# A change to a kernel

A Trainium2 kernel in Tile. Each change is traced through the code before it is run; then its result is given, and at the end why.

## The inputs

From the reference program:

~~~python
D_MODEL = 1024
BATCH = 1
SEQ = 512
DEPTH = 2
N_MIXERS = 2
N_GLA = (DEPTH + 1) // 2
N_NSA = DEPTH // 2
NORM_EPS = 1e-6
ROPE_THETA = 10000.0
NEG = -1e30
BIG = 1e9
GLA_HEADS = 4
GLA_DK = D_MODEL // 2 // GLA_HEADS
GLA_DV = D_MODEL // GLA_HEADS
GLA_QK = GLA_HEADS * GLA_DK
GLA_V = GLA_HEADS * GLA_DV
GLA_GATE_RANK = 16
GLA_GATE_NORMALIZER = 16.0
GLA_CHUNK = 64
GLA_IN = 2 * GLA_QK + GLA_V + GLA_GATE_RANK + GLA_V
NSA_HEADS = 16
NSA_GROUPS = 4
NSA_HPG = NSA_HEADS // NSA_GROUPS
NSA_DH = D_MODEL // NSA_HEADS
NSA_Q = NSA_HEADS * NSA_DH
NSA_KV = NSA_GROUPS * NSA_DH
CMP_BLOCK = 32
CMP_STRIDE = 16
CMP_HIDDEN = 256
SEL_BLOCK = 64
SEL_TOP = 16
WINDOW = 512
Q_BLOCK = 64
NSA_IN = NSA_Q + 6 * NSA_KV + 3 * NSA_HEADS + NSA_Q
DEPTH_2 = 1
N_HEADS = 16
HEAD_DIM = D_MODEL // N_HEADS
D_ATTN = N_HEADS * HEAD_DIM
BLOCK_Q = 128
SB_SCALE = HEAD_DIM ** -0.5
POOL_WINDOWS = (2, 4, 8, 16)
N_POOL_GROUPS = len(POOL_WINDOWS)
D_POOL = D_MODEL
IN_COLS = sum(SPLITS)
def setup_inputs(seed=0):
    out = dict(first_inputs(seed))
    for name, value in second_inputs(seed + 1).items():
        if name != "x":
            out[name + "_2"] = value
    return out
def setup_inputs(seed=0):
    import zlib
    import numpy as np
    out = dict(_drawn_inputs(seed))
    spreads = {}
    factors = {'gla_b_gk': 7.328,
     'nsa_b_gate': 8.0,
     'nsa_pe_k': 8.0,
     'nsa_pe_v': 2.81,
     'norm_gain_2': 8.0,
     'b_ada_2': 8.0,
     'pool_scale_2': 8.0}
    for name, (base, spread) in spreads.items():
        noise = np.random.default_rng([zlib.crc32(name.encode()), seed]).standard_normal(out[name].shape)
        drawn = base * np.exp(spread * noise) if base else spread * noise
        out[name] = __import__('jax').numpy.asarray(drawn.astype(out[name].dtype))
    for name, factor in factors.items():
        out[name] = (out[name] * factor).astype(out[name].dtype)
    return out
~~~

## The kernel

This version passes the check below. Parts that the changes do not touch are left out, as marked.

~~~python
import math
from contextlib import ExitStack
import numpy as np
import concourse.bass as bass
import concourse.tile as tile
from concourse import mybir
from concourse.masks import make_identity
from concourse._compat import with_exitstack
F32 = mybir.dt.float32
F32R = mybir.dt.float32r
BF16 = mybir.dt.bfloat16
I32 = mybir.dt.int32
# ... lines 13 to 15 left out
P = 128
T = 512
D = 1024
KC = D // P
NB = T // P
# ... lines 21 to 37 left out
def sb_steps(at=(2, 2, 2, 4)):
    seq = [("w", 0, 0)]
    for g in range(4):
        for n, step in enumerate((None, ("w", g, 1), ("pv", g, 0), ("w", g + 1, 0), ("pv", g, 1))):
            if step and step[1] < 4:
                seq.append(step)
            for pos, (kind, gg) in zip(at, (("q", g + 1), ("k", g + 1), ("v", g + 1), ("za", g))):
                if pos == n and gg < 4 and (kind, gg) != ("v", 1):
                    seq.append((kind, gg))
# ... lines 47 to 52 stand in the diff
_n = 0
for _name, _w in (("pre0", 8), ("post0", 8), ("pre1", 8), ("post1", 8), ("gain2", 8), ("pscale", 8),
                  ("fgain", 8), ("bada", 24), ("bgk", 4), ("hnorm", 2), ("inv", 1)):
# ... lines 56 to 59 left out
def tile_kernel(ctx, tc, xT, pos, vecs, w_gla, w_glr, w_gk, w_gla_out, w_nsa, w_tok, w_nsa_out, b_gate,
                pe_k, pe_v, ck1, cv1, ck2, cv2, cvec, w_ada, w_in2, pool_w, w_ba, w_bb, w_o2, out, dbg=None):
    nc = tc.nc
    V, S, G, TE = nc.vector, nc.scalar, nc.gpsimd, nc.tensor
    cp = ctx.enter_context(tc.tile_pool(name="consts", bufs=1))
    wp = ctx.enter_context(tc.tile_pool(name="weights", bufs=2))
    dp = ctx.enter_context(tc.tile_pool(name="dram", bufs=1, space=bass.MemoryType.DRAM))
    ps = ctx.enter_context(tc.tile_pool(name="psum", bufs=2, space=bass.MemoryType.PSUM))
    def f32(ap):
        return ap.bitcast(F32)
# ... lines 70 to 72 left out
        if dbg is not None and name in dbg:
# ... lines 74 to 78 left out
    def load_x(c, t0):
        nc.sync.dma_start(x[:, c:c + 2, t0:t0 + 256], xT[:, c:c + 2, t0:t0 + 256])
    def vc(name, i=0):
        o = VEC[name][0] + i
        return vec[:, o:o + 1]
    ones = cp.tile([P, P], F32, name="ones")
    V.memset(ones, 1.0)
    ident = cp.tile([P, P], F32, name="ident")
    make_identity(nc, ident)
    ident_b = cp.tile([P, P], BF16, name="ident_b")
    V.tensor_copy(ident_b, ident)
    neg = cp.tile([P, P], BF16, name="neg")
    negs = cp.tile([P, P], BF16, name="negs")
    for t_, base in ((neg, 0), (negs, -1)):
        G.memset(t_, 0.0)
        G.affine_select(t_, t_, pattern=[[-1, P]], compare_op=ALU.is_ge, fill=NEG, base=base,
                        channel_multiplier=1)
# ... lines 96 to 99 left out
    def load_unit(src, u, n=256, pool=None):
        hi = (pool or wp).tile([P, KC, n], F32R, tag="wh", name="w_hi")
        lo = (pool or wp).tile([P, KC, n], F32R, tag="wl", name="w_lo")
        h = n // 2
        for j in range(2):
            raw = wp.tile([P, KC, h], F32, tag="wr", name="w_raw", bufs=2)
            nc.sync.dma_start(raw, src[2 * u + j])
            s = slice(j * h, j * h + h)
            S.copy(hi[:, :, s], raw)
# ... lines 109 to 119 stand in the diff
    for o_, w_ in ((28, w_bb), (24, w_ba)):
# ... lines 121 to 140 stand in the diff
        wh, wl = unit
        s = slice(j * P, j * P + m)
        ts = slice(t0, t0 + tn)
        for k in range(KC):
# ... lines 145 to 148 left out
        wh, wl = unit
# ... lines 150 to 155 left out
        ts = slice(t0, t0 + tn)
# ... lines 157 to 174 left out
        V.tensor_scalar(t.bitcast(I32), v.bitcast(I32), 1, None, op0=ALU.logical_shift_right)
        V.tensor_scalar(y.bitcast(I32), t.bitcast(I32), -1, 0x5F3759DF, op0=ALU.mult, op1=ALU.add)
        V.tensor_scalar(h, v, -0.5, None, op0=ALU.mult)
        for _ in range(3):
# ... lines 179 to 182 left out
    class Squares:
# ... lines 184 to 187 left out
        def add(self, c, src, **kw):
            if c == 0:
                S.activation(self.acc, src, AF.Square, **kw)
                return
            q = npl.tile([P, 256], F32, tag="sq" + self.tag, name="sq", bufs=2)
# ... lines 193 to 206 stand in the diff
            TE.matmul(r[:, b * P:(b + 1) * P], ones, d, start=True, stop=True)
        return r[:, :256]
    def split_h(c, ts, tmp):
        S.copy(hH[:, c, ts], tmp)
# ... lines 211 to 215 left out
    rT = cp.tile([P, T], F32, name="rT")
# ... lines 217 to 220 left out
    def reload(pool, src, c, ts):
        r = pool.tile([P, 2, 256], F32, tag="xr", name="xr", bufs=2)
        nc.sync.dma_start(r, src[:, c:c + 2, ts])
        return r
    def boundary(wsrc, gain, xsrc, gain2, mods=None, keep=None):
        for t0 in HALVES:
# ... lines 227 to 237 stand in the diff
                    sq.add(m, p[:, :256])
                    S.activation(x[:, m, ts], p[:, :256], AF.Copy, scale=vc(gain, m))
            def post(t0, sq):
                ts = slice(t0, t0 + 256)
# ... lines 242 to 284 left out
    def rope_tables(after):
        with tc.tile_pool(name="rope", bufs=1) as rp:
# ... lines 287 to 333 left out
    with tc.tile_pool(name="gla", bufs=1) as gp:
        w_hi = wp.tile([P, KC, 272], F32R, tag="wh", name="w_hi")
# ... lines 336 to 353 stand in the diff
        wgk = gp.tile([16, 512], F32, name="wgk")
        nc.sync.dma_start(wgk, w_gk)
        keep = gp.tile([P, 8, 64], F32, name="keep")
        G.memset(keep, 1.0)
        G.memset(keep[:, :, 0:1], 0.0)
        glrT = gp.tile([16, T], F32, name="glrT")
        GV = [gp.tile([P, NB, 256], F32, tag="gv", name="gv", bufs=2) for h in range(2)]
        uvs.append(unit(w_gla, 4))
        for c in range(0, KC, 2):
# ... lines 363 to 369 stand in the diff
                V.tensor_scalar(gv[:, tb], pv[:, :256], rc[:, tb:tb + 1], None, op0=ALU.mult)
# ... lines 371 to 377 stand in the diff
            ts = slice(t0, t0 + 256)
            if t0:
                sq = Squares("x")
                for c in range(KC):
                    scaled_split(c, ts, vc("pre0", c))
                for c in range(KC):
                    sq.add(c, x[:, c, ts])
            gla_v(0, uvs[0], GV[0], (t0 // P, t0 // P + 1), lambda: row_scales(t0, sq))
# ... lines 386 to 392 stand in the diff
            S.activation(e1, e1, AF.Exp, scale=-1.0)
            S.activation(e1, e1, AF.Ln, bias=1.0)
            ls = gp.tile([P, T], F32, tag="ls", name="ls", bufs=2)
            V.tensor_scalar(ls, pu, vc("bgk", h), 0.0, op0=ALU.add, op1=ALU.min)
            V.tensor_sub(ls, ls, e1)
# ... lines 398 to 403 left out
        def gla_q(h, uq):
            b = B[h]
# ... lines 406 to 412 stand in the diff
                                   op1=ALU.mult)
            dec = gp.tile([P, NB, 2], F32, tag="dec", name="dec", bufs=2)
            S.activation(dec.rearrange("p a b -> p (a b)"), b[:, :, 63], AF.Exp, scale=1.0 / 16)
            qi = gp.tile([P, NB, 2, 64], F32, tag="qi", name="qi", bufs=2)
            G.tensor_copy(qi[:, :, 0], qe[:, :, 0])
# ... lines 418 to 421 left out
        def gla_k(h, uk, dec):
            b = B[h]
            ex2 = gp.tile([P, T], F32, tag="ex", name="ex2", bufs=2)
            S.activation(ex2, b.rearrange("p c i -> p (c i)"), AF.Exp, scale=-1.0 / 16)
            G.tensor_mul(ex2, ex2, rT)
            ex3 = gp.tile([P, 8, 64], F32, tag="ex3", name="ex3", bufs=2)
            V.tensor_sub(ex3, b[:, :, 63:64].to_broadcast([P, 8, 64]), b)
# ... lines 429 to 435 stand in the diff
            kb = gp.tile([P, NB, 2, 64], F32, tag="kb", name="kb", bufs=2)
            V.tensor_mul(ke.rearrange("p a b i -> p (a b i)"), pk, ex2)
            V.tensor_mul(kd.rearrange("p a b i -> p (a b i)"), pk, ex3f)
            G.tensor_copy(kb[:, :, 1], kd[:, :, 1])
            V.tensor_mul(kb[:, :, 0], kd[:, :, 0], dec[:, :, 1:2].to_broadcast([P, NB, 64]))
            return ke, kd, kb
# ... lines 442 to 448 stand in the diff
            qe, qi, dec, db = HQ[h]
            ke, kd, kb = HK[h]
            St = gp.tile([P, 256], F32, tag="St", name="St", bufs=2)
# ... lines 452 to 458 stand in the diff
                aT = gp.tile([P, P], F32, tag="aT", name="aT", bufs=2)
                G.memset(aT[64:128, 0:64], 0.0)
                V.tensor_copy(aT[0:64], pa[0:64, 0:128])
# ... lines 462 to 468 stand in the diff
                scr = gp.tile([P, 256], F32, tag="scr", name="scr", bufs=2)
# ... lines 470 to 480 stand in the diff
                        V.tensor_copy(Sn, pst[:, :256])
                    else:
                        V.scalar_tensor_tensor(Sn, St, db[:, a:a + 1], pst[:, :256], op0=ALU.mult, op1=ALU.add)
                    St = Sn
            V.tensor_scalar(ss, ss, 1.0 / 256, EPS, op0=ALU.mult, op1=ALU.add)
            y = rsqrt(ss[:], NB)
            for a in range(NB):
                G.tensor_scalar(on[:, a], on[:, a], y[:, a:a + 1], 0.0, op0=ALU.mult, op1=ALU.add)
            ON[h] = on
        def gla_gate(h):
            on = ON[h]
# ... lines 492 to 498 stand in the diff
                V.scalar_tensor_tensor(gz[:, c], pt, vc("hnorm", j), gz[:, c], op0=ALU.mult, op1=ALU.mult)
        adas = ExitStack()
        steps = ada_steps(adas.enter_context(tc.tile_pool(name="ada", bufs=1)), gz[:, 3, T - 1:T])
        def ada(n):
            for _ in range(n):
                next(steps, None)
        HQ, HK = {}, {}
# ... lines 506 to 541 left out
    with tc.tile_pool(name="nsa", bufs=1) as gp:
# ... lines 543 to 546 left out
        G.affine_select(cmask, cmask, pattern=[[P, NB], [-16, 32]], compare_op=ALU.is_ge, fill=NEG, base=-31,
                        channel_multiplier=1)
        rv = gp.tile([P, 1], F32, name="rv")
        G.memset(rv, 1.0)
        G.affine_select(rv, rv, pattern=[[0, 1]], compare_op=ALU.is_ge, fill=0.0, base=-31, channel_multiplier=1)
# ... lines 552 to 555 left out
        G.memset(vcm, 0.0)
        gates = gp.tile([P, NB, 48], F32, name="gates")
        og = x
# ... lines 559 to 565 stand in the diff
                rest()
            for i, (_, tb, p, _) in enumerate(jobs):
                u = i // 2
                nv = 280 if u == 0 else 232
                V.tensor_scalar(vv[:, tb, u * 280:u * 280 + nv], p[:, :nv], rc[:, tb:tb + 1], None, op0=ALU.mult)
# ... lines 571 to 577 left out
        def rope(p1, p2):
# ... lines 579 to 583 left out
            V.tensor_mul(tm2, p1, sinT)
            V.tensor_mul(tm, p2, sinT)
            V.tensor_mul(r2, p2, cosT)
            V.tensor_sub(r1, r1, tm)
# ... lines 588 to 602 stand in the diff
            def load_w1(src, m):
                t_ = xp.tile([P, 16, P], F32, tag="cw1", name="cw1", bufs=2)
                nc.sync.dma_start(t_, src[m])
                return t_
            w1k = [load_w1(ck1, m) for m in range(2)]
            STK = []
            for which, ped in enumerate((pe_k, pe_v)):
                st = xp.tile([P, 4, T], F32, tag="cst", name="cst", bufs=2)
                if which == 0:
                    r1, r2 = rope_unit(4)
                    for g in range(4):
                        for i, t_ in enumerate((r1, r2)):
                            nc.sync.dma_start(st[32 * i:32 * i + 32, g], t_[32 * g:32 * g + 32])
# ... lines 616 to 622 stand in the diff
                pe = xp.tile([P, 16], F32, tag="pe", name="pe", bufs=2)
                nc.sync.dma_start(pe, ped)
                stv = st[:, :, 0:496].rearrange("p g (c i) -> p g c i", i=16)
                for g in range(4):
                    S.copy(st[64:128, g, 0:496], st[0:64, g, 16:512])
                    V.tensor_add(stv[:, g], stv[:, g], pe[:, None, :].to_broadcast([P, 31, 16]))
                STK.append(stv)
            def compress(which, w1s, w2d):
                stv = STK[which]
                hid = xp.tile([P, 2, 4, 32], F32, tag="hid", name="hid", bufs=2)
# ... lines 633 to 639 stand in the diff
                    S.activation(hid[:, m, :, 0:31], ph[:, :124].rearrange("p (g c) -> p g c", g=4), AF.Silu)
# ... lines 641 to 654 stand in the diff
                                          stop=(m == 1), tile_position=(0, 32 * i))
                        for i in range(4):
                            s = slice(32 * i, 32 * i + 32)
                            V.tensor_copy(vcm[s, g, i], pg[s, :64])
            compress(0, w1k, ck2)
            compress(1, [load_w1(cv1, m) for m in range(2)], cv2)
        for br in range(2):
            r1, r2 = rope_unit(5 + br)
            for g in range(4):
                t_ = stack(r1, r2, g)
                S.copy(K2[0:64, g, br], t_)
                V.tensor_sub(K2[64:128, g, br], t_, f32(K2[0:64, g, br]))
        with tc.tile_pool(name="nsa_at", bufs=1) as tp:
            OFF = [0, 128, 384, 768]
            QS = {}
            def nsa_q(g):
                r1, r2 = rope_unit(g)
                Q, Qf = [], []
# ... lines 673 to 685 stand in the diff
                sc = tp.tile([P, T], F32, tag="cmp", name="csc", bufs=3)
                S.copy(sc, pc)
# ... lines 688 to 694 stand in the diff
                for qb in range(NB):
                    V.tensor_add(Pc[:, qb], pt[:, qb * P:(qb + 1) * P].rearrange("p (i c) -> p i c", i=4),
                                 cmask[:, qb:qb + 1].to_broadcast([P, 4, 32]))
                Pcf = Pc.rearrange("p a i c -> p (a i) c")
                st1 = tp.tile([P, 16], F32, tag="st1", name="st1")
# ... lines 700 to 702 left out
                st2 = tp.tile([P, NB, 4], F32, tag="st2", name="st2")
                st2f = st2.rearrange("p a i -> p (a i)")
                V.tensor_reduce(st2f, Pcf, axis=AX.X, op=ALU.add)
                V.reciprocal(st2f, st2f)
                V.tensor_mul(st2, st2, gates[:, :, 12 * g:12 * g + 12].rearrange("p a (i b) -> p a i b",
# ... lines 708 to 714 stand in the diff
                S.copy(PcT, pt2)
                return PcT
# ... lines 717 to 731 stand in the diff
                        TE.matmul(pp[:, :, n - P:n], ident_b, neg[:, None, :].to_broadcast([P, 2, P]),
                                  start=False, stop=True)
                        parts = [(pp[:, b], b) for b in range(2)]
                        V.tensor_reduce(nmx[:, qb], pp, axis=AX.X, op=ALU.max, negate=True)
# ... lines 736 to 742 stand in the diff
                            V.tensor_reduce(nmx[:, qb, b:b + 1], p[:, :n], axis=AX.X, op=ALU.max, negate=True)
                            parts.append((p[:, :n], b))
# ... lines 745 to 768 stand in the diff
                            V.tensor_copy(ph[:, :n], pt[:, :n])
                        ops.append(ph)
                    for b in range(2):
                        o = 64 * b
                        vs = slice(b * 256 + g * 64, b * 256 + g * 64 + 64)
# ... lines 774 to 782 left out
                t1 = tp.tile([64, T], F32, tag="t1", name="t1", bufs=1)
                S.copy(t1, pv[64:128, :])
                V.tensor_add(x[o:o + 64, c], t1, pv[0:64, :])
            def nsa_z(g):
# ... lines 787 to 793 stand in the diff
                    S.activation(zz, zz, AF.Silu)
                    V.tensor_mul(x[:, c], x[:, c], zz)
            PB, PC = {}, {}
# ... lines 797 to 812 left out
    with tc.tile_pool(name="sb_qk", bufs=1) as qp, tc.tile_pool(name="sb_v", bufs=2) as vp, ExitStack() as later:
        gp = None
        zero = vp.tile([P, 1], F32, name="zero", bufs=1)
        G.memset(zero, 0.0)
        OFF = [0, 128, 384, 768]
        TQ, TK, SV = {}, {}, {}
        def sb_v(g, uv, tbs):
# ... lines 820 to 831 stand in the diff
                if i // 2 not in SV:
                    SV[i // 2] = vp.tile([P, NB, 256], F32, tag="SV", name="SV", bufs=2)
                V.tensor_copy(SV[i // 2][:, tb], p[:, :256])
# ... lines 835 to 847 stand in the diff
                    S.copy(q[64:128, ts], f32(q[0:64, ts]))
# ... lines 849 to 860 stand in the diff
        done = set()
# ... lines 862 to 868 stand in the diff
                if (g, j) in done:
                    V.tensor_mul(zt, p, zt)
                    V.tensor_mul(x[:, c], x[:, c], zt)
# ... lines 872 to 910 stand in the diff
                        V.tensor_copy(ph[:, :n], pt[:, :n])
                    ops[i] = ph
# ... lines 913 to 916 left out
            c = 2 * g + pr
            done.add((g, pr))
            if g in done:
                V.tensor_mul(x[:, c], pv, x[:, c])
# ... lines 921 to 938 stand in the diff
                sb_v(g, unit(w_in2, 8 + g), range(NB))
            else:
                {"q": sb_q, "k": sb_k, "za": sb_za}[kind](g, unit(w_in2, base[kind] + g))
        dump("sb_og", x[:])
    with tc.tile_pool(name="br", bufs=1) as gp:
# ... lines 944 to 948 left out
        G.iota(icnt, pattern=[[1, 16]], base=1, channel_multiplier=0, allow_small_or_imprecise_dtypes=True)
        V.reciprocal(icnt, icnt)
        DD, PW = {}, {}
        def pool_diff(g):
            win = WINDOWS[g]
            uu = unit(w_in2, 16 + g)
            pw = gp.tile([P, 2, 256], F32, tag="zt", name="pw", bufs=4)
            nc.sync.dma_start(pw, pool_w[:, g])
# ... lines 957 to 963 stand in the diff
                cur = u0
                sh = 1
                while sh < win:
                    nx = gp.tile([P, T], F32, tag="us", name="us", bufs=3)
# ... lines 968 to 971 left out
                d = gp.tile([P, T], F32, tag="us", name="ud", bufs=3)
# ... lines 973 to 983 left out
        def pool_out(g):
            dH, dL, pwh, pwl = DD[g]
# ... lines 986 to 997 stand in the diff
                    TE.matmul(pm, pwh[:, k, js], dL[:, k], start=False, stop=False)
                    TE.matmul(pm, pwl[:, k, js], dH[:, k], start=False, stop=(k == 1))
                V.scalar_tensor_tensor(zt, pm, vc("pscale", c), zt, op0=ALU.mult, op1=ALU.mult)
                S.copy(pH[:, c], zt)
# ... lines 1002 to 1007 left out
        for c in range(KC):
            S.copy(aH[:, c], x[:, c])
            V.tensor_sub(aL[:, c], x[:, c], f32(aH[:, c]))
        def merge(src_m, src_w, oH, oL, add):
            for i in range(4):
# ... lines 1013 to 1019 stand in the diff
                    sgs.append(sg)
# ... lines 1021 to 1027 stand in the diff
                        V.tensor_add(x[:, m], x[:, m], sg)
                    else:
                        V.tensor_mul(x[:, m], p2, sg)
# ... lines 1031 to 1035 left out
    with tc.tile_pool(name="wout", bufs=2) as pool:
        us = [unit(w_o2, u) for u in range(2)] + [load_unit(w_o2, u, pool=pool) for u in (2, 3)]
        for t0 in HALVES:
            ts = slice(t0, t0 + 256)
            sq = Squares("o")
# ... lines 1041 to 1054 stand in the diff
    w = np.asarray(w)
    k, m = w.shape
# ... lines 1057 to 1059 left out
def layout(inp):
# ... lines 1061 to 1079 left out
    us = [rot(w[:, 256 * j:256 * j + 256]) for j in range(4)]
# ... lines 1081 to 1101 left out
def kernel(**inputs):
# ... lines 1103 to 1107 left out
    for name in ARGS:
        arrays[f"in_{name}_dram"] = a[name]
        args.append(nc.dram_tensor(f"in_{name}_dram", a[name].shape, mybir.dt.from_np(a[name].dtype),
                                   kind="ExternalInput").ap())
    args.append(nc.dram_tensor("out_0_dram", (P, KC, T), F32, kind="ExternalOutput").ap())
# ... lines 1113 to 1117 left out
~~~

## The check

Each version is built for the chip and then run in the instruction-level simulator with its race detector on. The run must end, and the outputs must be finite and agree with the reference within bounds. A version can fail by a data race, a semaphore race, a deadlock, NaN or inf, wrong values, a read of memory that it has not written, or a refusal by the build. The simulator fills memory that was never written with NaN and refuses most reads of bytes that still belong to an earlier tile. Tile gives a tile its slot at its first write; tiles of one tag take their slots in the order in which the code first writes them, while other ready work may be reordered; a deadlock over slots is found when the kernel is built. The race detector takes semaphore waits and drains, with what follows from them, as order. Queue order serves between TensorE's matmuls and transposes, except in the row-tile case below; on another engine it does not order a compute instruction's write after an earlier compute instruction's read, whatever the distance. It also counts as data races, when nothing orders them, two engines on one PSUM bank and 32-partition quadrant, reads included; two matmuls from different row tiles of one tiling mode into one bank and quadrant; and two Pool instructions in which different Q7 cores both read or both write the same 16 partitions, the cores being counted from each operand's start partition. A wait on an engine's compute instruction covers its earlier compute instructions. Most reads of SBUF or PSUM bytes last written under another tensor's name are refused, padding included.

## Change 1, to the kernel above

~~~diff
--- before.py
+++ after.py
@@ -47,6 +47,12 @@
     return seq
 BND = ((0, 1), (1, 3))
 ADA = (2, 2, 2, 2, 2, 2)
+DEPTH = 1
+PB_ = {"pj": 2, "sc": 3, "tr": 2, "pv": 1}
+BF = {"sg": 3, "be": 2, "sf": 2, "SW": 4, "PTs": 4, "SQ": 6, "SK": 6, "PTn": 3, "PB": 4, "e1": 2, "Q2": 4, "stk": 4}
+KST = 4
+WLP = 0
+FP = ()
 NSA_STEPS = nsa_steps(1, 6)
 SB_STEPS = sb_steps((0, 1, 2, 3))
 VEC = {}
@@ -109,11 +115,11 @@
             V.tensor_sub(lo[:, :, s], raw, f32(hi[:, :, s]))
         return hi, lo
     ORDER = [(w_gla, u) for u in (4, 7, 8, 0, 2, 5, 6, 1, 3, 9, 10)]
-    ORDER += [(w_gla_out, 0), (w_gla_out, 1), (w_tok, 0), (w_tok, 1)]
+    ORDER += [(w_gla_out, 0), (w_gla_out, 1), None, (w_tok, 0), (w_tok, 1)]
     ORDER += [(w_nsa, u) for u in (4, 7, 5, 6)]
     ORDER += [(w_nsa, st_[1] + (8 if st_[0] == "z" else 0)) for st_ in NSA_STEPS if st_[0] in ("q", "z")]
-    ORDER += [(w_nsa_out, 0), (w_nsa_out, 1)]
-    ORDER += [(w_in2, 8), (w_in2, 9)]
+    ORDER += [(w_nsa_out, 0), (w_nsa_out, 1), None]
+    ORDER += [(w_in2, 8), (w_in2, 9), None]
     base = {"q": 0, "k": 4, "v": 8, "za": 12}
     ORDER += [(w_in2, base[st_[0]] + st_[1]) for st_ in SB_STEPS if st_[0] in base]
     ORDER += [(w_in2, u) for u in (16, 17, 20, 18, 21, 19, 22, 23)]
@@ -121,20 +127,20 @@
         for u in range(4):
             ORDER += [(w_in2, o_ + u), (w_, u)]
     ORDER += [(w_o2, 0), (w_o2, 1)]
-    order = iter(ORDER)
     ahead = []
-    def prefetch():
-        o_ = next(order, None)
-        if o_ is not None:
+    def prefetch(depth=1):
+        while len(ahead) < depth and ORDER and ORDER[0]:
+            o_ = ORDER.pop(0)
             ahead.append((o_, load_unit(*o_, n=280 if o_[0] is w_tok else 256)))
-    def unit(src, u, more=True):
-        if not ahead:
-            prefetch()
+    def unit(src, u):
+        prefetch()
         o_, t_ = ahead.pop(0)
         assert o_[0] is src and o_[1] == u
-        if more:
-            prefetch()
+        prefetch(DEPTH)
         return t_
+    def go_on():
+        ORDER.pop(0)
+        prefetch()
     def psum(tag="pj", bufs=2):
         return ps.tile([P, 512], F32, tag=tag, name="ps_" + tag, bufs=bufs)
     def proj_feat(unit, j, p, aH, aL, m=P, t0=0, tn=T):
@@ -193,14 +199,14 @@
             S.activation(q, src, AF.Square, **kw)
             (G if c in self.pool_adds else V).tensor_add(self.acc, self.acc, q)
         def rstd(self):
-            p = psum("tr")
+            p = psum("tr", PB_["tr"])
             for b in range(2):
                 TE.matmul(p[:, b:b + 1], self.acc[:, b * P:(b + 1) * P], ones[:, 0:1], start=True, stop=True)
             v = npl.tile([P, 2], F32, tag="rsv", name="rsv", bufs=2)
             V.tensor_scalar(v, p[:, 0:2], 1.0 / D, EPS, op0=ALU.mult, op1=ALU.add)
             return rsqrt(v, 2)
     def spread(y):
-        r = psum("tr")
+        r = psum("tr", PB_["tr"])
         for b in range(2):
             d = npl.tile([P, P], F32, tag="rsd", name="rsd", bufs=2)
             V.tensor_scalar(d, ident, y[:, b:b + 1], None, op0=ALU.mult)
@@ -227,11 +233,11 @@
             for c in range(KC):
                 split_h(c, slice(t0, t0 + 256), x[:, c, t0:t0 + 256])
         with tc.tile_pool(name="wout", bufs=2) as pool:
-            us = [unit(wsrc, u, more=(u == 0)) for u in range(2)] + [load_unit(wsrc, u, pool=pool) for u in (2, 3)]
-            prefetch()
+            us = [unit(wsrc, u) for u in range(2)] + [load_unit(wsrc, u, pool=pool) for u in (2, 3)]
+            go_on()
             def out(t0, sq, m0):
                 ts = slice(t0, t0 + 256)
-                jobs = [(us[m // 2], m % 2, psum("sc", 3) if m0 % 4 else psum()) for m in range(m0, m0 + 2)]
+                jobs = [(us[m // 2], m % 2, psum("sc", PB_["sc"]) if m0 % 4 else psum("pj", PB_["pj"])) for m in range(m0, m0 + 2)]
                 proj_feats(jobs, hH, hL, t0, 256)
                 for m in range(m0, m0 + 2):
                     p = jobs[m - m0][2]
@@ -336,18 +342,18 @@
         w_lo = wp.tile([P, KC, 272], F32R, tag="wl", name="w_lo")
         raws = [wp.tile([P, KC, 136], F32, tag="wr", name="w_raw", bufs=2) for _ in range(2)]
         sq = Squares("x")
-        for k in (0, 4):
-            load_x(k, 0)
+        for k in range(0, KC, KST):
+            for c in range(k, k + KST, 2):
+                load_x(c, 0)
             for j in range(2):
-                nc.sync.dma_start(raws[j][:, k:k + 4], w_glr[j][:, k:k + 4])
-                if j == 0:
-                    load_x(k + 2, 0)
-            for c in range(k, k + 4):
+                nc.sync.dma_start(raws[j][:, k:k + KST], w_glr[j][:, k:k + KST])
+            for c in range(k, k + KST):
                 scaled_split(c, slice(0, 256), vc("pre0", c))
             for j in range(2):
                 s = slice(j * 136, j * 136 + 136)
-                S.copy(w_hi[:, k:k + 4, s], raws[j][:, k:k + 4])
-                V.tensor_sub(w_lo[:, k:k + 4, s], raws[j][:, k:k + 4], f32(w_hi[:, k:k + 4, s]))
+                S.copy(w_hi[:, k:k + KST, s], raws[j][:, k:k + KST])
+                (G if WLP else V).tensor_sub(w_lo[:, k:k + KST, s], raws[j][:, k:k + KST],
+                                             f32(w_hi[:, k:k + KST, s]))
         for c in range(KC):
             sq.add(c, x[:, c, 0:256])
         uvs = [(w_hi, w_lo)]
@@ -363,7 +369,7 @@
             load_x(c, 256)
         def gla_v(h, uv, gv, tbs, then=lambda: None):
             n = 272 if h == 0 else 256
-            jobs = [(uv, tb, psum("sc", 3) if h % 2 else psum(), n) for tb in tbs]
+            jobs = [(uv, tb, psum("sc", PB_["sc"]) if h % 2 else psum("pj", PB_["pj"]), n) for tb in tbs]
             proj_toks(jobs, hH, hL)
             then()
             for _, tb, pv, _ in jobs:
@@ -371,7 +377,7 @@
                 if h == 0:
                     gl = gp.tile([P, 16], F32, tag="gl", name="gl", bufs=2)
                     V.tensor_scalar(gl, pv[:, 256:272], rc[:, tb:tb + 1], None, op0=ALU.mult)
-                    pt = psum("pv", 1)
+                    pt = psum("pv", PB_["pv"])
                     TE.transpose(pt[:16, :P], gl, ident)
                     S.copy(glrT[:, tb * P:(tb + 1) * P], pt[:16, :P])
         for t0 in HALVES:
@@ -386,7 +392,7 @@
             gla_v(1, uvs[1], GV[1], (t0 // P, t0 // P + 1))
         B = {}
         for h in range(4):
-            pu = psum()
+            pu = psum("pj", PB_["pj"])
             TE.matmul(pu, wgk[:, h * P:(h + 1) * P], glrT, start=True, stop=True)
             e1 = gp.tile([P, T], F32, tag="e1", name="e1", bufs=2)
             S.activation(e1, pu, AF.Abs, bias=vc("bgk", h))
@@ -406,7 +412,7 @@
             ex = gp.tile([P, T], F32, tag="ex", name="ex", bufs=2)
             S.activation(ex, b.rearrange("p c i -> p (c i)"), AF.Exp, scale=1.0 / 16)
             G.tensor_mul(ex, ex, rT)
-            pq = psum()
+            pq = psum("pj", PB_["pj"])
             proj_feat(uq, h % 2, pq, hH, hL)
             qe = gp.tile([P, NB, 2, 64], F32, tag="qe", name="qe", bufs=2)
             V.scalar_tensor_tensor(qe.rearrange("p a b i -> p (a b i)"), pq, float(P) ** -0.5, ex, op0=ALU.mult,
@@ -429,7 +435,7 @@
             ex3f = ex3.rearrange("p c i -> p (c i)")
             S.activation(ex3f, ex3f, AF.Exp, scale=1.0 / 16)
             G.tensor_mul(ex3f, ex3f, rT)
-            pk = psum()
+            pk = psum("pj", PB_["pj"])
             proj_feat(uk, h % 2, pk, hH, hL)
             ke = gp.tile([P, NB, 2, 64], F32, tag="ke", name="ke", bufs=2)
             kd = gp.tile([P, NB, 2, 64], F32, tag="kd", name="kd", bufs=2)
@@ -442,7 +448,7 @@
         def gla_z(h):
             uz = unit(w_gla, 7 + h)
             for j in range(2):
-                pz = psum()
+                pz = psum("pj", PB_["pj"])
                 proj_feat(uz, j, pz, hH, hL)
                 V.tensor_mul(gz[:, 2 * h + j], pz, rT)
         def gla_core(h, gv):
@@ -452,7 +458,7 @@
             on = gp.tile([P, NB, 256], F32, tag="on", name="on", bufs=4)
             ss = gp.tile([P, NB], F32, tag="ss", name="ss", bufs=2)
             for a in range(NB):
-                pa = psum("sc", 3)
+                pa = psum("sc", PB_["sc"])
                 TE.matmul(pa[0:64, 0:64], ke[:, a, 0], qe[:, a, 0], start=True, stop=True)
                 TE.matmul(pa[0:64, 64:128], kd[:, a, 0], qe[:, a, 1], start=True, stop=True)
                 TE.matmul(pa[64:128, 64:128], ke[:, a, 1], qe[:, a, 1], start=True, stop=True)
@@ -462,7 +468,7 @@
                 V.tensor_copy(aT[64:128, 64:128], pa[64:128, 64:128])
                 G.affine_select(aT, aT, pattern=[[1, P]], compare_op=ALU.is_ge, fill=0.0, base=0,
                                 channel_multiplier=-1)
-                po = psum("pv", 1)
+                po = psum("pv", PB_["pv"])
                 TE.matmul(po[:, :256], aT, gv[:, a], start=True, stop=(a == 0))
                 if a > 0:
                     TE.matmul(po[:, :256], qi[:, a].rearrange("p b i -> p (b i)"), St, start=False, stop=True)
@@ -470,11 +476,11 @@
                 S.activation(scr, po[:, :256], AF.Square, accum_out=ss[:, a:a + 1])
                 V.tensor_copy(on[:, a], po[:, :256])
                 if a < NB - 1:
-                    pt = psum("tr", 2)
+                    pt = psum("tr", PB_["tr"])
                     TE.transpose(pt[:, :P], kb[:, a].rearrange("p b i -> p (b i)"), ident)
                     kt = gp.tile([P, P], F32, tag="kt", name="kt", bufs=2)
                     S.copy(kt, pt[:, :P])
-                    pst = psum("sc", 3)
+                    pst = psum("sc", PB_["sc"])
                     TE.matmul(pst[:, :256], kt, gv[:, a], start=True, stop=True)
                     Sn = gp.tile([P, 256], F32, tag="St", name="St", bufs=2)
                     if a == 0:
@@ -492,7 +498,7 @@
             zz = gz[:, 2 * h:2 * h + 2].rearrange("p a t -> p (a t)")
             S.activation(zz, zz, AF.Silu)
             for j in range(2):
-                pt = psum("tr", 2)
+                pt = psum("tr", PB_["tr"])
                 for a in range(NB):
                     TE.transpose(pt[:, a * P:(a + 1) * P], on[:, a, j * P:(j + 1) * P], ident)
                 c = 2 * h + j
@@ -559,7 +565,7 @@
         uts = [unit(w_tok, u) for u in range(2)]
         for t0 in HALVES:
             tbs = (t0 // P, t0 // P + 1)
-            jobs = [(uts[u], tb, psum("sc", 3) if u else psum(), 280) for u in range(2) for tb in tbs]
+            jobs = [(uts[u], tb, psum("sc", PB_["sc"]) if u else psum("pj", PB_["pj"]), 280) for u in range(2) for tb in tbs]
             for js in (jobs,) if t0 else (jobs[:2], jobs[2:]):
                 proj_toks(js, hH, hL)
             if t0:
@@ -588,15 +594,15 @@
             V.tensor_add(r2, r2, tm2)
             return r1, r2
         def stack(r1, r2, i):
-            t_ = gp.tile([64, T], F32, tag="stk", name="stk", bufs=4)
+            t_ = gp.tile([64, T], F32, tag="stk", name="stk", bufs=BF["stk"])
             for n, r in enumerate((r1, r2)):
                 nc.sync.dma_start(t_[32 * n:32 * n + 32], r[32 * i:32 * i + 32])
             return t_
         def rope_unit(i):
             u = unit(w_nsa, i)
-            p1 = psum()
+            p1 = psum("pj", PB_["pj"])
             proj_feat(u, 0, p1, hH, hL)
-            p2 = psum()
+            p2 = psum("pj", PB_["pj"])
             proj_feat(u, 1, p2, hH, hL)
             return rope(p1, p2)
         with tc.tile_pool(name="cmp", bufs=1) as xp:
@@ -616,7 +622,7 @@
                 else:
                     u = unit(w_nsa, 7)
                     for j in range(2):
-                        p = psum()
+                        p = psum("pj", PB_["pj"])
                         proj_feat(u, j, p, hH, hL)
                         for e in range(2):
                             V.tensor_mul(st[0:64, 2 * j + e], p[64 * e:64 * e + 64], rT[64 * e:64 * e + 64])
@@ -633,7 +639,7 @@
                 G.memset(hid, 0.0)
                 for m in range(2):
                     w1 = w1s[m]
-                    ph = psum("sc", 3)
+                    ph = psum("sc", PB_["sc"])
                     for i in range(16):
                         TE.matmul(ph[:, :124], w1[:, i], stv[:, :, :, i], start=(i == 0),
                                   stop=(i == 15))
@@ -641,14 +647,14 @@
                 w2 = xp.tile([P, 2, 64], F32, tag="cw2", name="cw2", bufs=2)
                 nc.sync.dma_start(w2, w2d)
                 if which == 0:
-                    pc = psum("sc", 3)
+                    pc = psum("sc", PB_["sc"])
                     for m in range(2):
                         TE.matmul(pc[:64, :P], w2[:, m], hid[:, m].rearrange("p g c -> p (g c)"), start=(m == 0),
                                   stop=(m == 1))
                     S.activation(kcm.rearrange("p g c -> p (g c)"), pc[:64, :P], AF.Copy, scale=0.125)
                 else:
                     for g in range(4):
-                        pg = psum("sc", 3)
+                        pg = psum("sc", PB_["sc"])
                         for i in range(4):
                             for m in range(2):
                                 TE.matmul(pg[32 * i:32 * i + 32, :64], hid[:, m, g], w2[:, m], start=(m == 0),
@@ -673,13 +679,13 @@
                 for i in range(4):
                     t_ = stack(r1, r2, i)
                     Qf.append(t_)
-                    q = tp.tile([P, T], F32R, tag="Q2", name="Q2", bufs=4)
-                    qs = tp.tile([64, T], F32R, tag="Q2s", name="Q2s", bufs=4)
+                    q = tp.tile([P, T], F32R, tag="Q2", name="Q2", bufs=BF["Q2"])
+                    qs = tp.tile([64, T], F32R, tag="Q2s", name="Q2s", bufs=BF["Q2"])
                     S.activation(q[0:64], t_, AF.Copy, scale=0.125)
                     V.tensor_copy(q[64:128], f32(q[0:64]))
                     V.scalar_tensor_tensor(qs, t_, 0.125, f32(q[0:64]), op0=ALU.mult, op1=ALU.subtract)
                     Q.append((q, qs))
-                pc = psum("sc", 3)
+                pc = psum("sc", PB_["sc"])
                 for i in range(4):
                     TE.matmul(pc[32 * i:32 * i + 32, :], kcm[:, g], Qf[i], start=True, stop=True,
                               tile_position=(0, 32 * i))
@@ -688,7 +694,7 @@
                 QS[g] = Q, sc
             def nsa_cmp(g):
                 sc = QS[g][1]
-                pt = psum("tr", 2)
+                pt = psum("tr", PB_["tr"])
                 for qb in range(NB):
                     TE.transpose(pt[:, qb * P:(qb + 1) * P], sc[:, qb * P:(qb + 1) * P], ident)
                 Pc = tp.tile([P, NB, 4, 32], F32, tag="cmp", name="Pc", bufs=3)
@@ -708,7 +714,7 @@
                                                                                   b=3)[:, :, :, 0])
                 V.tensor_scalar(st2[:, 0], st2[:, 0], rv, None, op0=ALU.mult)
                 V.tensor_mul(Pcf, Pcf, st2f[:, :, None].to_broadcast([P, 16, 32]))
-                pt2 = psum("tr", 2)
+                pt2 = psum("tr", PB_["tr"])
                 for qb in range(NB):
                     TE.transpose(pt2[:, qb * P:(qb + 1) * P], Pc[:, qb].rearrange("p i c -> p (i c)"), ident)
                 PcT = tp.tile([P, T], F32, tag="cmp", name="PcT", bufs=3)
@@ -717,15 +723,14 @@
             def nsa_p(g, i):
                 h = 4 * g + i
                 q, qs = QS[g][0][i]
-                pbs = [tp.tile([P, 1280], F32, tag="PB", name="PB", bufs=4) for _ in range(2)]
+                pbs = [tp.tile([P, 1280], F32, tag="PB", name="PB", bufs=BF["PB"]) for _ in range(2)]
                 sm = tp.tile([P, NB, 2], F32, tag="sm", name="sm", bufs=4)
-                V.memset(sm, 0.0)
                 nmx = tp.tile([P, NB, 2], F32, tag="nmx", name="nmx", bufs=4)
                 for qb in range(NB):
                     n = P * (qb + 1)
                     s = slice(qb * P, (qb + 1) * P)
                     if qb < 2:
-                        p = psum("sc", 3)
+                        p = psum("sc", PB_["sc"])
                         pp = p[:, :2 * n].rearrange("p (b n) -> p b n", b=2)
                         TE.matmul(pp, q[:, s], K2[:, g, :, 0:n], start=True, stop=False)
                         TE.matmul(pp, qs[:, s], K2[0:64, g, :, 0:n], start=False, stop=False)
@@ -736,7 +741,7 @@
                     else:
                         parts = []
                         for b in range(2):
-                            p = psum("sc", 3)
+                            p = psum("sc", PB_["sc"])
                             TE.matmul(p[:, :n], q[:, s], K2[:, g, b, 0:n], start=True, stop=False)
                             TE.matmul(p[:, :n], qs[:, s], K2[0:64, g, b, 0:n], start=False, stop=False)
                             TE.matmul(p[:, n - P:n], ident_b, neg, start=False, stop=True)
@@ -745,24 +750,25 @@
                     for pp_, b in parts:
                         S.activation(pbs[b][:, OFF[qb]:OFF[qb] + n], pp_, AF.Exp, bias=nmx[:, qb, b:b + 1],
                                      accum_out=sm[:, qb, b:b + 1])
-                    V.reciprocal(sm[:, qb], sm[:, qb])
-                    V.tensor_mul(sm[:, qb], sm[:, qb], gates[:, qb, 3 * h + 1:3 * h + 3])
+                V.reciprocal(sm, sm)
+                V.tensor_mul(sm, sm, gates[:, :, 3 * h + 1:3 * h + 3])
+                for qb in range(NB):
                     for b in range(2):
-                        o = slice(OFF[qb], OFF[qb] + n)
+                        o = slice(OFF[qb], OFF[qb] + P * (qb + 1))
                         G.tensor_scalar(pbs[b][:, o], pbs[b][:, o], sm[:, qb, b:b + 1], 0.0, op0=ALU.mult,
                                         op1=ALU.add)
                 return pbs
             def nsa_pv(g, i, pbs, PcT):
-                pv = psum("pv", 1)
+                pv = psum("pv", PB_["pv"])
                 for kb in range(NB):
                     n = T - kb * P
                     ops = []
                     for b in range(2):
-                        pt = psum("tr", 2)
+                        pt = psum("tr", PB_["tr"])
                         for qb in range(kb, NB):
                             TE.transpose(pt[:, (qb - kb) * P:(qb - kb + 1) * P],
                                          pbs[b][:, OFF[qb] + kb * P:OFF[qb] + (kb + 1) * P], ident)
-                        ph = tp.tile([P, T], F32, tag="PT", name="PT", bufs=3)
+                        ph = tp.tile([P, T], F32, tag="PT", name="PT", bufs=BF["PTn"])
                         if b:
                             S.copy(ph[:, :n], pt[:, :n])
                         else:
@@ -787,7 +793,7 @@
                 u = unit(w_nsa, 8 + g)
                 for j in range(2):
                     c = 2 * g + j
-                    p = psum()
+                    p = psum("pj", PB_["pj"])
                     proj_feat(u, j, p, hH, hL)
                     zz = tp.tile([P, T], F32, tag="cmp", name="zz", bufs=3)
                     V.tensor_mul(zz, p, rT)
@@ -820,12 +826,12 @@
             if g not in SV:
                 SV[g] = vp.tile([P, NB, 256], F32, tag="SV", name="SV", bufs=2)
             for tb in tbs:
-                p = psum()
+                p = psum("pj", PB_["pj"])
                 proj_tok(uv, tb, p, 256, hH, hL)
                 V.tensor_copy(SV[g][:, tb], p[:, :256])
         def sb_vs(uvs, t0):
             tbs = (t0 // P, t0 // P + 1)
-            jobs = [(uvs[g], tb, psum("sc", 3) if g else psum(), 256) for g in range(2) for tb in tbs]
+            jobs = [(uvs[g], tb, psum("sc", PB_["sc"]) if g else psum("pj", PB_["pj"]), 256) for g in range(2) for tb in tbs]
             for js in (jobs,) if t0 else (jobs[:2], jobs[2:]):
                 proj_toks(js, hH, hL)
             for i, (_, tb, p, _) in enumerate(jobs):
@@ -835,13 +841,13 @@
         def sb_q(g, u, t0=0, tn=T):
             ts = slice(t0, t0 + tn)
             for j in range(2):
-                p = psum()
+                p = psum("pj", PB_["pj"])
                 proj_feat(u, j, p, hH, hL, t0=t0, tn=tn)
                 for e in range(2):
                     pe_ = p[64 * e:64 * e + 64, :tn]
                     if t0 == 0:
-                        TQ[g, 2 * j + e] = (qp.tile([P, T], F32R, tag="SQ", name="SQ", bufs=6),
-                                            qp.tile([64, T], F32R, tag="SQs", name="SQs", bufs=6))
+                        TQ[g, 2 * j + e] = (qp.tile([P, T], F32R, tag="SQ", name="SQ", bufs=BF["SQ"]),
+                                            qp.tile([64, T], F32R, tag="SQs", name="SQs", bufs=BF["SQ"]))
                     q, qs = TQ[g, 2 * j + e]
                     S.activation(q[0:64, ts], pe_, AF.Copy, scale=0.125)
                     V.scalar_tensor_tensor(qs[:, ts], pe_, 0.125, f32(q[0:64, ts]), op0=ALU.mult, op1=ALU.subtract)
@@ -849,12 +855,12 @@
         def sb_k(g, u, t0=0, tn=T):
             ts = slice(t0, t0 + tn)
             for j in range(2):
-                p = psum()
+                p = psum("pj", PB_["pj"])
                 proj_feat(u, j, p, hH, hL, t0=t0, tn=tn)
                 for e in range(2):
                     pe_ = p[64 * e:64 * e + 64, :tn]
                     if t0 == 0:
-                        TK[g, 2 * j + e] = qp.tile([P, T], F32R, tag="SK", name="SK", bufs=6)
+                        TK[g, 2 * j + e] = qp.tile([P, T], F32R, tag="SK", name="SK", bufs=BF["SK"])
                     k_ = TK[g, 2 * j + e]
                     S.copy(k_[0:64, ts], pe_)
                     V.tensor_sub(k_[64:128, ts], pe_, f32(k_[0:64, ts]))
@@ -862,7 +868,7 @@
         def sb_za(g, u):
             for j in range(2):
                 c = 2 * g + j
-                p = psum()
+                p = psum("pj", PB_["pj"])
                 proj_feat(u, j, p, hH, hL)
                 zt = gp.tile([P, T], F32, tag="zt", name="zt", bufs=2)
                 S.activation(zt, p, AF.Sigmoid)
@@ -872,39 +878,44 @@
                 else:
                     V.tensor_mul(x[:, c], p, zt)
             done.add(g)
-        def sb_w(g, i):
-            q, qs = TQ[g, i]
-            k_ = TK[g, i]
-            w = gp.tile([P, 1280], F32, tag="SW", name="SW", bufs=4)
+        def sb_w(g, pr):
+            w = gp.tile([P, 2, 1280], F32, tag="SW", name="SW", bufs=2)
             for qb in range(NB):
                 n = P * (qb + 1)
                 s = slice(qb * P, (qb + 1) * P)
-                p = psum("sc", 3)
-                TE.matmul(p[:, :n], q[:, s], k_[:, 0:n], start=True, stop=False)
-                TE.matmul(p[:, :n], qs[:, s], k_[0:64, 0:n], start=False, stop=False)
-                TE.matmul(p[:, n - P:n], ident_b, negs, start=False, stop=True)
-                sg = gp.tile([P, T], F32, tag="sg", name="sg", bufs=2)
-                be = gp.tile([P, T], F32, tag="be", name="be", bufs=2)
-                S.activation(be[:, :n], p[:, :n], AF.Sigmoid, scale=-1.0)
-                S.activation(sg[:, :n], p[:, :n], AF.Sigmoid)
-                sf = gp.tile([P, T + 1], F32, tag="sf", name="sf", bufs=2)
-                G.memset(sf[:, n:n + 1], 1.0)
-                V.tensor_tensor_scan(sf[:, 0:n][:, ::-1], be[:, 0:n][:, ::-1], zero[:, 0:1].to_broadcast([P, n]), 1.0,
-                                     ALU.mult, ALU.add)
-                G.tensor_mul(w[:, OFF[qb]:OFF[qb] + n], sg[:, :n], sf[:, 1:n + 1])
+                for es in ((0, 1),) if qb < 2 else ((0,), (1,)):
+                    m = len(es)
+                    p = psum("sc", PB_["sc"])[:, :m * n].rearrange("p (e n) -> p e n", e=m)
+                    for j, e in enumerate(es):
+                        (q, qs), k_ = TQ[g, 2 * pr + e], TK[g, 2 * pr + e]
+                        TE.matmul(p[:, j], q[:, s], k_[:, 0:n], start=True, stop=False)
+                        TE.matmul(p[:, j], qs[:, s], k_[0:64, 0:n], start=False, stop=False)
+                        TE.matmul(p[:, j, n - P:n], ident_b, negs, start=False, stop=True)
+                    sg = gp.tile([P, T], F32, tag="sg", name="sg",
+                                 bufs=BF["sg"])[:, :m * n].rearrange("p (e n) -> p e n", e=m)
+                    be = gp.tile([P, T], F32, tag="be", name="be",
+                                 bufs=BF["be"])[:, :m * n].rearrange("p (e n) -> p e n", e=m)
+                    S.activation(be, p, AF.Sigmoid, scale=-1.0)
+                    S.activation(sg, p, AF.Sigmoid)
+                    sf = SF.pop(0)
+                    SF.append(sf)
+                    for j in range(m):
+                        V.tensor_tensor_scan(sf[:, j, T - n:T][:, ::-1], be[:, j][:, ::-1],
+                                             zero[:, 0:1].to_broadcast([P, n]), 1.0, ALU.mult, ALU.add)
+                    G.tensor_mul(w[:, es[0]:es[-1] + 1, OFF[qb]:OFF[qb] + n], sg, sf[:, 0:m, T - n + 1:T + 1])
             return w
         def sb_pv(g, pr, W):
             pair = (2 * pr, 2 * pr + 1)
-            pv = psum("pv", 1)
+            pv = psum("pv", PB_["pv"])
             for kb in range(NB):
                 n = T - kb * P
                 ops = {}
                 for i in pair:
-                    pt = psum("tr", 2)
+                    pt = psum("tr", PB_["tr"])
                     for qb in range(kb, NB):
                         TE.transpose(pt[:, (qb - kb) * P:(qb - kb + 1) * P],
-                                     W[i][:, OFF[qb] + kb * P:OFF[qb] + (kb + 1) * P], ident)
-                    ph = gp.tile([P, T], F32, tag="PT", name="PT", bufs=4)
+                                     W[:, i % 2, OFF[qb] + kb * P:OFF[qb] + (kb + 1) * P], ident)
+                    ph = gp.tile([P, T], F32, tag="PT", name="PT", bufs=BF["PTs"])
                     if i % 2:
                         S.copy(ph[:, :n], pt[:, :n])
                     else:
@@ -921,18 +932,21 @@
             else:
                 V.tensor_copy(x[:, c], pv)
         W = {}
-        uvs = [unit(w_in2, 8 + g, more=(g == 0)) for g in range(2)]
+        uvs = [unit(w_in2, 8 + g) for g in range(2)]
         with tc.tile_pool(name="sb_first", bufs=2) as fp:
             uq, uk = load_unit(w_in2, 0, pool=fp), load_unit(w_in2, 4, pool=fp)
-            prefetch()
+            go_on()
             for t0 in HALVES:
                 sb_vs(uvs, t0)
                 sb_q(0, uq, t0, 256)
                 sb_k(0, uk, t0, 256)
         gp = later.enter_context(tc.tile_pool(name="sb", bufs=1))
+        SF = [gp.tile([P, 2, T + 1], F32, name="SF") for _ in range(2)]
+        for sf in SF:
+            G.memset(sf[:, :, T:T + 1], 1.0)
         for kind, g, *pr in SB_STEPS:
             if kind == "w":
-                W[g, pr[0]] = {i: sb_w(g, i) for i in (2 * pr[0], 2 * pr[0] + 1)}
+                W[g, pr[0]] = sb_w(g, pr[0])
             elif kind == "pv":
                 sb_pv(g, pr[0], W[g, pr[0]])
             elif kind == "v":
@@ -957,7 +971,7 @@
             dH = gp.tile([P, 2, T], F32R, tag="dH", name="dH", bufs=2)
             dL = gp.tile([P, 2, T], F32R, tag="dL", name="dL", bufs=2)
             for j in range(2):
-                p = psum()
+                p = psum("pj", PB_["pj"])
                 proj_feat(uu, j, p, hH, hL)
                 u0 = gp.tile([P, T], F32, tag="zt", name="u0", bufs=4)
                 V.tensor_copy(u0, p)
@@ -986,12 +1000,12 @@
             uz = unit(w_in2, 20 + g)
             for j in range(2):
                 c = 2 * g + j
-                p = psum()
+                p = psum("pj", PB_["pj"])
                 proj_feat(uz, j, p, hH, hL)
                 zt = gp.tile([P, T], F32, tag="zt", name="zt", bufs=4)
                 S.activation(zt, p, AF.Sigmoid)
                 V.tensor_mul(zt, p, zt)
-                pm = psum("sc", 3)
+                pm = psum("sc", PB_["sc"])
                 js = slice(j * P, (j + 1) * P)
                 for k in range(2):
                     TE.matmul(pm, pwh[:, k, js], dH[:, k], start=(k == 0), stop=False)
@@ -1013,7 +1027,7 @@
                 um = unit(w_in2, src_m + i)
                 sgs = []
                 for j in range(2):
-                    p = psum()
+                    p = psum("pj", PB_["pj"])
                     proj_feat(um, j, p, hH, hL)
                     sg = gp.tile([P, T], F32, tag="zt", name="sgm", bufs=4)
                     S.activation(sg, p, AF.Sigmoid)
@@ -1021,7 +1035,7 @@
                 uw = unit(src_w, i)
                 for j in range(2):
                     m, sg = 2 * i + j, sgs[j]
-                    p2 = psum("sc", 3)
+                    p2 = psum("sc", PB_["sc"])
                     proj_feat(uw, j, p2, oH, oL)
                     if add:
                         V.tensor_mul(sg, p2, sg)
@@ -1041,14 +1055,20 @@
             for m in range(KC):
                 if m % 2 == 0:
                     xo = reload(pool, x2d, m, ts)
-                p = psum()
+                p = psum("pj", PB_["pj"])
                 proj_feat(us[m // 2], m % 2, p, hH, hL, t0=t0, tn=256)
                 V.scalar_tensor_tensor(x[:, m, ts], p[:, :256], mod[:, 16 + m:17 + m], xo[:, m % 2], op0=ALU.mult,
                                        op1=ALU.add)
                 sq.add(m, x[:, m, ts])
             r = spread(sq.rstd())
+            if FP:
+                S.copy(rT[:, ts], r)
             for c in range(KC):
-                V.scalar_tensor_tensor(x[:, c, ts], x[:, c, ts], vc("fgain", c), r, op0=ALU.mult, op1=ALU.mult)
+                if c in FP:
+                    G.scalar_tensor_tensor(x[:, c, ts], x[:, c, ts], vc("fgain", c), rT[:, ts], op0=ALU.mult,
+                                           op1=ALU.mult)
+                else:
+                    V.scalar_tensor_tensor(x[:, c, ts], x[:, c, ts], vc("fgain", c), r, op0=ALU.mult, op1=ALU.mult)
                 if c % 2 == 1:
                     nc.sync.dma_start(out[:, c - 1:c + 1, ts], x[:, c - 1:c + 1, ts])
 def _units(w, n=P):
~~~

### Trace

1. The hunks in diff order.
 - Constants: `DEPTH = 1`, `PB_`, `BF`, `KST = 4`, `WLP = 0`, `FP = ()`.
 - `ORDER` gains three `None` marks; `prefetch`, `unit` and the new `go_on` share `ahead` (weight tags `wh`, `wl`, `wr`).
 - `rstd`, `spread` and all `psum` calls: counts now come from `PB_`.
 - `boundary`: `more=` replaced by `go_on()`.
 - GLA start: load order of `x` and `raws`, and the engine choice for `w_lo`.
 - `stack`, `Q2`, `PB`, `PT`, `SQ`, `SK`: counts from `BF`.
 - `nsa_p`: the memset of `sm` goes; reciprocal and gate product move after the loop; the Pool scaling gets its own loop.
 - `sb_w`: both heads of a pair in one `SW` tile [P, 2, 1280], bufs 2; shared PSUM for `qb < 2`; `sf` becomes one of two long-lived `SF` tiles.
 - `sb_pv`: reads `W[:, i % 2, ...]`.
 - End: optional Pool path under `FP`.

2. PSUM counts. `{"pj": 2, "sc": 3, "tr": 2, "pv": 1}` makes 8 tiles of [P, 512] fp32, 2048 bytes each, so 8 banks. The Trainium skill's PSUM page gives 8 banks of 2 KiB per partition. The old counts were 2, 3, 2, 1. Nothing moves.

3. Prefetch by hand. First `unit(w_gla, 4)`: `prefetch()` loads it, it is popped, and `prefetch(1)` loads (w_gla, 7). At the first boundary `unit(w_gla_out, 0)` pops and loads unit 1; `unit(w_gla_out, 1)` pops and meets `ORDER[0] is None`, so it loads nothing. Units 2 and 3 are loaded into `wout`, then `go_on()` pops the `None` and loads (w_tok, 0). The second boundary behaves alike and ends by loading (w_in2, 8). In the SB phase, `unit(w_in2, 8)` loads 9, `unit(w_in2, 9)` stops at the third `None`, `uq` and `uk` follow, then `go_on()` loads the next SB unit. At the very end `ORDER` is empty and the loop condition is false. Does any pop hit a mismatch? Each `None` stands directly after the unit that used `more=False`, so the assertion sequence is unchanged.

4. GLA start. With `KST = 4`, trip k=0 loads `x` pairs 0 and 2, both `raws` slices 0:4, then splits c=0..3; trip k=4 does the second half. `WLP` is 0, so `V.tensor_sub` stays. Each piece of `raws` is written before it is read. Closed by `raws[j][:, k:k + KST]` covering 0:4 and 4:8.

5. `nsa_p` without the memset. Is some element of `sm` unwritten when `V.reciprocal(sm, sm)` reads it all? For qb 0 and 1, `parts = [(pp[:, b], b) for b in range(2)]`; for qb 2 and 3 the b loop appends both. All 8 columns get `accum_out=sm[:, qb, b:b + 1]`. Could the accumulator add to old bytes? In `gla_core`, `ss` is created with no memset among its printed lines and receives `accum_out=ss[:, a:a + 1]`; its values feed the norm, so that output must be an overwrite for the passing version to be right. The gate operand `gates[:, :, 3 * h + 1:3 * h + 3]` is [P, 4, 2], equal to `sm`. The scaling widths `P * (qb + 1)` match the old `n`.

6. `sb_w` in PSUM. At qb=0, m=2, n=128: 256 columns; at qb=1, n=256: 512 columns, exactly one bank. At qb=2 and 3, m=1, n=384 and 512. Does the `start=True` of j=1 spoil j=0? The PSUM page says it clears bits of the bank, not data; j=0 has already issued its three matmuls, including `stop=True`, and TensorE writes land in issue order. j=1 then accumulates only in its own columns. No fault.

7. `sb_w` indices. The scan writes `sf[:, j, T - n:T]` backwards; the product reads `T - n + 1:T + 1`, the suffix shifted by one, with column T set to 1.0 by the memset. At n=512 that is 1:513 of 513 columns. The output `w[:, es[0]:es[-1] + 1, OFF[qb]:OFF[qb] + n]` has m rows, and for es=(1,) row 1 gets the j=0 result. `sb_pv` reads `i % 2`, which is 0 and 1 for either pair. Values agree.

8. The `SF` tiles. `SF = [gp.tile([P, 2, T + 1], F32, name="SF") for _ in range(2)]` stands in `gp`, opened with `tc.tile_pool(name="sb", bufs=1)`. No `tag` and no `bufs` are given. How many slots are there? An untagged tile takes its name as tag, tiles of one tag share the slots, and the count falls back to the pool's 1. The same form elsewhere, `st1` in `nsa_cmp`, makes one tile per call in a bufs=1 pool. By contrast `GV` and `raws`, where two tiles of one list live together, carry an explicit `tag` and `bufs=2`. So both `SF` tiles contend for one slot.

9. Does that only serialise, or lock? `for sf in SF: G.memset(sf[:, :, T:T + 1], 1.0)` gives SF0 the slot at its first write. SF1's first write needs SF0 released, and a release depends on all accessors of the tile. `SF.pop(0)` with `SF.append(sf)` alternates the two. One `sb_w` has six trips: qb0 SF0, qb1 SF1, qb2/e0 SF0, qb2/e1 SF1, qb3/e0 SF0, qb3/e1 SF1; eight calls repeat this. SF0 is therefore still used in the last call.

10. Can every SF0 use run without SF1? Take `be`, bufs 2. Trip 2 writes the second `be` tile; its reader is the scan into SF1, which waits for SF1's slot. Trip 3 reuses the first slot after trip 1's scan and can run. Trip 4 needs the slot held by trip 2's `be`, which is not released. Tiles of one tag are first written in code order, so trip 5's `be`, an SF0 trip, stays behind trip 4. Thus SF0's later uses wait on `be`, `be` waits on SF1's scan, that waits on SF1's slot, and the slot waits on SF0's later uses. The cycle is closed. `SW` with bufs=2 closes a second one: the third `w` needs the first released by `sb_pv`, whose transposes need columns made through SF1.

11. Would extra slots be implied by the list? Nothing printed supplies them: `bufs=1` is the pool's, and the two names are identical. Only a naming rule that made each untagged call distinct would avoid the cycle, and it would contradict sharing by default tag.

12. Remaining places. `SW` is 2 × 10240 bytes, as 4 × 5120 before; `sg` grows by 2048, and `sf` of 2 × 2052 becomes one slot of 4104. Growth is small and the full pool sum cannot be formed. `FP` is empty, so the Pool branch at the end never runs and `V.scalar_tensor_tensor` remains.

13. Weighing. Prefetch, `sm`, PSUM sharing and scan indices hold. The one fault is two simultaneously live `SF` tiles on a one-slot tag, certain on every schedule and met while the kernel is built. The forecast is a slot deadlock.

Verdict before the run: it deadlocks (chance of passing: 14 in 100).

### Result

The version deadlocked.

~~~text
DeadlockException: Deadlock detected!
Tile SF_7461 (needed by I-7463, InstMemset from kernel.py::946) is waiting for a slot of tag 'SF' (without tag= or offset=, a tile's tag is its name) of pool 'sb' (bufs=1); all of that tag's slots are held by SF_7460.
Tile be_7518 (needed by I-7519, InstActivation from kernel.py::898) is waiting for a slot of tag 'be' (without tag= or offset=, a tile's tag is its name) of pool 'sb' (bufs=2); all of that tag's slots are held by be_7487, be_7508.
Tile ps_sc_7628 (needed by I-7629, InstMatmult from kernel.py::891) is waiting for a slot of tag 'sc' of pool 'psum' (bufs=3); all of that tag's slots are held by ps_sc_7513, ps_sc_7523, ps_sc_7614.
Tile SQ_8033 (needed by I-8035, InstActivation from kernel.py::852) is waiting for a slot of tag 'SQ' (without tag= or offset=, a tile's tag is its name) of pool 'sb_qk' (bufs=6); all of that tag's slots are held by SQ_7160, SQ_7165, SQ_7568, SQ_7573, SQ_7603, SQ_7608.
Tile ps_pj_8157 (needed by I-8158, InstMatmult from kernel.py::151) is waiting for a slot of tag 'pj' of pool 'psum' (bufs=2); all of that tag's slots are held by ps_pj_8008, ps_pj_8043.
Tile w_raw_8459 (needed by I-8460, InstDMACopy from kernel.py::112) is waiting for a slot of tag 'wr' of pool 'weights' (bufs=2); all of that tag's slots are held by w_raw_8275, w_raw_8279.
Tile w_hi_8273 (needed by I-8277, InstTensorCopy from kernel.py::114) is waiting for a slot of tag 'wh' of pool 'weights' (bufs=2); all of that tag's slots are held by w_hi_7998, w_hi_8147.
If the tiles on a line above must be live at the same time, raise bufs= for their tag or give some of them another tag.
  line 1133, in kernel: with tile.TileContext(nc) as tc:
~~~

## Trying a fix

Steps 8 to 10 found this fault. The message's SF_7461 is the second tile of the list, refused at its memset because SF_7460 holds the single slot of tag 'SF' in pool 'sb' (bufs=1); be_7518, waiting behind be_7487 and be_7508, is the link of step 10.

~~~diff
--- before.py
+++ after.py
@@ -942,5 +942,5 @@
                 sb_k(0, uk, t0, 256)
         gp = later.enter_context(tc.tile_pool(name="sb", bufs=1))
-        SF = [gp.tile([P, 2, T + 1], F32, name="SF") for _ in range(2)]
+        SF = [gp.tile([P, 2, T + 1], F32, name="SF", bufs=2) for _ in range(2)]
         for sf in SF:
             G.memset(sf[:, :, T:T + 1], 1.0)
~~~

With `bufs=2` each of the two `SF` tiles has its own slot, so both memsets run at once and the scans can alternate; `be` and `SW` then drain in code order. The new cost is one more slot of 4104 bytes per partition in pool `sb`, beside `sg` with three slots; the pool total cannot be summed from the printed lines. Column T is written once and never overwritten. Space is the main risk, and a small one. Chance of passing: 85 in 100.

The patched version passed the check.

The run confirms that two slots cure the deadlock and that the space fits; the patched version was not run on a chip. Nothing is given up: the long-lived pair and its alternation stay, with no order added. The first text calls be_7518 "the link of step 10", but step 10 has trip 4 waiting on trip 2; be_7518 is trip 5's tile, and trips 2 and 4 hold both slots.

## Why change 1 failed

The message states the rule: without `tag=`, a tile's tag is its name. The pool's `bufs=1` then gives both tiles of the list one slot, and `SF.append(sf)` keeps the first in use up to the last `sb_w` call, so it cannot be released for the second. Before the change the tile was made in each trip with `tag="sf"` and `bufs=2`, and was released after its own product.

On a chip. The build stops while the instructions are being ordered, so no program exists and nothing reaches a chip.

The trace in hindsight. Steps 8 to 10 decided it. Step 10 is false in one detail: trip 4 does not need "the slot held by trip 2's `be`". It takes the slot that trip 3 frees after its scan into SF0. The tile that waits is trip 5's, with no slot because trips 2 and 4 both wait on SF1; it does not stay behind an unplaced trip 4. The ring that step 10 concludes still closes. The second ring, through `SW`, is not in the message and was not tested alone. Step 8 is false in calling `st1` "the same form": `st1` carries `tag="st1"`, so it is no example of an untagged tile. The rule that step 8 applies to `SF` is right all the same. Step 11's doubt over naming is settled by the message's own words. The patched version differs only in the slot count of `SF`, so steps 3 to 7 hold there under the check.

To carry over. When per-trip scratch tiles are replaced by several long-lived tiles, check that each has its own tag (its name, where no tag is given), or that `bufs` covers all that are live together, because tiles of one tag in a pool share its slots.
